# A change to a kernel

A Trainium2 kernel in Tile. Each change is traced through the code before it is run; then its result is given, and at the end why.

## The inputs

From the reference program:

~~~python
D_MODEL = 1024
BATCH = 1
SEQ = 256
DEPTH = 2
D_FF = 2816
NORM_EPS = 1e-6
FFN_RES_WEIGHT = 0.5
GM_WIDTH = 512
GM_GROUPS = 4
GM_CHUNK = 128
RET_HEADS = 4
RET_DK = 64
RET_DV = 128
RET_CHUNK = 128
NSA_HEADS = 8
NSA_KV = 2
NSA_REP = NSA_HEADS // NSA_KV
NSA_DH = 64
CMP_LEN = 32
CMP_STRIDE = 16
CMP_HIDDEN = 128
SLC_BLOCK = 64
N_SELECT = 16
WINDOW = 512
Q_BLOCK = 128
N_NSA_BRANCH = 3
N_MIXERS = 3
MIX_WIDTH = 512
IN_SPLITS = (GM_WIDTH, GM_WIDTH, RET_HEADS * RET_DK, RET_HEADS * RET_DK, RET_HEADS * RET_DV, RET_HEADS * RET_DV, NSA_HEADS * NSA_DH, 6 * NSA_KV * NSA_DH, N_NSA_BRANCH * NSA_HEADS)
D_IN = sum(IN_SPLITS)
BIG = 1e9
NEG = -1e30
kernel_name = 'hybrid_gmlp_retention_nsa_macaron'
_first_inputs = setup_inputs
_narrow_inputs = setup_inputs
~~~

The reference program's inputs, by name, type and shape:

~~~text
x: float32 [1, 256, 1024]
ffn1_norm: float32 [2, 1024]
ffn1_w1: float32 [2, 1024, 5632]
ffn1_w2: float32 [2, 2816, 1024]
mix_norm: float32 [2, 1024]
w_in: float32 [2, 1024, 3864]
gm_ln_g: float32 [2, 512]
gm_ln_b: float32 [2, 512]
gm_ws: float32 [2, 4, 128, 128]
gm_bs: float32 [2, 4, 128]
ret_gn_g: float32 [2, 512]
ret_gn_b: float32 [2, 512]
cmp_pos: float32 [2, 2, 32, 64]
cmp_w1: float32 [2, 2, 2048, 128]
cmp_w2: float32 [2, 2, 128, 64]
w_branch_out: float32 [2, 3, 512, 1024]
w_merge_gate: float32 [2, 1024, 3072]
b_merge_gate: float32 [2, 3072]
w_o: float32 [2, 1024, 1024]
ffn2_norm: float32 [2, 1024]
ffn2_w1: float32 [2, 1024, 5632]
ffn2_w2: float32 [2, 2816, 1024]
final_norm: float32 [1024]
~~~

## The kernel

This version passes the check below. Parts that the changes do not touch are left out, as marked.

~~~python
from contextlib import ExitStack
import concourse.bass as bass
import concourse.tile as tile
from concourse import mybir
from concourse._compat import with_exitstack
F32 = mybir.dt.float32
F32R = mybir.dt.float32r
AF = mybir.ActivationFunctionType
ALU = mybir.AluOpType
AX = mybir.AxisListType
L = 2
D = 1024
T = 256
FF = 2816
NJ = FF // 128
EPS = 1e-6
NEG = -1e30
GC = 0.7978845608028654
GS = 0.21145921592590802
W2_SPLIT = (8, 8, 6)
SLOT = 1024
TB = 6
CMPD = 9.0
G_S = 3.6
G_T = 2.2
CLK = [0]
@with_exitstack
# ... lines 28 to 47 left out
):
    nc = tc.nc
    PSUM = bass.MemoryType.PSUM
    const = ctx.enter_context(tc.tile_pool(name="const", bufs=1))
    ring = ctx.enter_context(tc.tile_pool(name="ring", bufs=1))
    act = ctx.enter_context(tc.tile_pool(name="act", bufs=1))
    ps = ctx.enter_context(tc.tile_pool(name="ps", bufs=1, space=PSUM))
    ctx.enter_context(tc.manual_schedule(engines={mybir.EngineType.PE}))
    uid = [0]
    def nm(s):
        uid[0] += 1
        return f"{s}_{uid[0]}"
    def ctile(shape, src, eng, name, bufs=1):
        t = const.tile(shape, F32, tag=name, name=nm(name), bufs=bufs)
        eng.dma_start(t, src)
        return t
    def s4(dt=F32R):
        return act.tile([128, 4, 256], dt, tag="s4", name=nm("s4"), bufs=12)
    def x8(tag, dt=F32R):
        return act.tile([128, 8, 256], dt, tag=tag, name=nm(tag), bufs=2)
    def t2(tag="t2", bufs=TB):
        return act.tile([128, 512], F32, tag=tag, name=nm(tag), bufs=bufs)
    def small(n, tag="small", bufs=24):
        return act.tile([128, n], F32, tag=tag, name=nm(tag), bufs=bufs)
    def pmm():
        return ps.tile([128, 512], F32, tag="mm", name=nm("mm"), bufs=3)
    def psc():
        return ps.tile([128, 512], F32, tag="sc", name=nm("sc"), bufs=3)
    def pso():
        return ps.tile([128, 512], F32, tag="o", name=nm("o"), bufs=2)
    V = nc.vector
    S = nc.scalar
    G = nc.gpsimd
    clk = [0.0]
    sides = []
    def mm(o, lhsT, rhs, start, stop):
        nc.tensor.matmul(o, lhsT=lhsT, rhs=rhs, start=start, stop=stop)
        n = 1
        for d in rhs.shape[1:]:
            n *= d
        if lhsT.dtype == F32R:
            clk[0] += max(n / 2400.0, 0.107) + 0.0025
        else:
            clk[0] += max(4 * n / 2400.0, 0.214)
    def transpose(o, i):
        nc.tensor.transpose(o, i, ident)
        clk[0] += 0.109
    class Side:
        def __init__(self, gen):
            self.gen, self.wake, self.done = gen, clk[0], False
        def ready(self):
            w_ = self.wake
            return w_() if callable(w_) else clk[0] >= w_
        def step(self):
            try:
                d = next(self.gen)
                self.wake = d if callable(d) else clk[0] + d
            except StopIteration:
                self.done = True
                sides.remove(self)
    def side(gen):
        sd = Side(gen)
        sides.append(sd)
        return sd
    def run_sides():
        for sd in list(sides):
            if not sd.done and sd.ready():
                sd.step()
    def finish(cond):
        while not cond():
            n = 0
            for sd in list(sides):
                if cond():
                    return
                if not sd.done and (not callable(sd.wake) or sd.wake()):
                    sd.step()
                    n += 1
            assert n
    woff = [0]
    def piece(kn, n, cuts=1, between=None):
        raw = ring.tile([128, SLOT], F32, tag="raw", name=nm("raw"), bufs=3)
        hi = ring.tile([128, SLOT], F32R, tag="hi", name=nm("hi"), bufs=4)
        lo = ring.tile([128, SLOT], F32R, tag="lo", name=nm("lo"), bufs=4)
        o, m = woff[0], kn * n
        woff[0] += 128 * m
        src = w[o:o + 128 * m].rearrange("(p f) -> p f", p=128)
        for c in range(cuts):
            if between:
                between(c)
            s_ = slice(c * m // cuts, (c + 1) * m // cuts)
            nc.sync.dma_start(raw[:, s_], src[:, s_])
            S.copy(hi[:, s_], raw[:, s_])
            V.tensor_tensor(out=lo[:, s_], in0=raw[:, s_], in1=hi[:, s_].bitcast(F32), op=ALU.subtract)
        h3 = hi[:, :m].rearrange("p (k n) -> p k n", n=n)
        l3 = lo[:, :m].rearrange("p (k n) -> p k n", n=n)
        return [(h3[:, k], l3[:, k]) for k in range(kn)]
    def mm_feat(o, wk, ak, first, last):
        n = len(wk)
        for i in range(n):
            wh, wl = wk[i]
            ah, al = ak[i]
            mm(o, lhsT=wh, rhs=ah, start=first and i == 0, stop=False)
            mm(o, lhsT=wh, rhs=al, start=False, stop=False)
            mm(o, lhsT=wl, rhs=ah, start=False, stop=last and i == n - 1)
            yield
    def mm_tok(o, wk, ak, half, first, last):
        n = len(wk)
        t = slice(half * 128, half * 128 + 128)
        for i in range(n):
            wh, wl = wk[i]
            ah, al = ak[i]
            mm(o, lhsT=ah[:, t], rhs=wh, start=first and i == 0, stop=False)
            mm(o, lhsT=ah[:, t], rhs=wl, start=False, stop=False)
            mm(o, lhsT=al[:, t], rhs=wh, start=False, stop=last and i == n - 1)
            yield
    C = {}
    g_norm = ctile([128, 7, 8], norms, nc.sync, "gnorm")
    xall = const.tile([128, 8, 256], F32, tag="x", name="x")
    xs = [xall[:, k] for k in range(8)]
    ones = const.tile([128, 128], F32, tag="ones", name="ones")
    G.memset(ones, 1.0)
    mhalf = const.tile([128, 4], F32, tag="mhalf", name="mhalf")
    G.memset(mhalf, -0.5)
    ident = None
    BF = mybir.dt.bfloat16
    def load_consts():
        C["alibi"] = const.tile([128, 8, 256], BF, tag="alibi", name="alibi")
        for i in range(2):
            tmp = s4(F32)
            nc.sync.dma_start(tmp, c_alibi[:, 4 * i:4 * i + 4])
            G.tensor_copy(C["alibi"][:, 4 * i:4 * i + 4], tmp)
        C["decay"] = ctile([128, 4, 256], c_decay, nc.sync, "decay")
        C["ccmp"] = ctile([128, 2, 2, 4, 2, 16], c_cmp, nc.sync, "ccmp")
        C["vm"] = ctile([128, 8], c_vm, nc.sync, "vm")
    def norm_begin(i):
        st = {"i": i, "n": 0, "q": []}
        if i < 6:
            st["h"], st["l"] = x8("xh"), x8("xl")
            st["a"] = [(st["h"][:, k], st["l"][:, k]) for k in range(8)]
        st["acc"] = act.tile([128, 256], F32, tag="acc", name=nm("acc"), bufs=1)
        return st
    def norm_tile(st, k):
        if st["i"] < 6:
            g = g_norm[:, st["i"], k:k + 1]
            S.activation(st["h"][:, k], xs[k], AF.Copy, scale=g)
            V.scalar_tensor_tensor(st["l"][:, k], xs[k], g, st["h"][:, k].bitcast(F32), op0=ALU.mult, op1=ALU.subtract)
        if st["n"] == 0:
            G.tensor_tensor(out=st["acc"], in0=xs[k], in1=xs[k], op=ALU.mult)
        else:
            q = act.tile([128, 256], F32, tag="sq", name=nm("sq"), bufs=1)
            G.tensor_tensor(out=q, in0=xs[k], in1=xs[k], op=ALU.mult)
            G.tensor_tensor(out=st["acc"], in0=st["acc"], in1=q, op=ALU.add)
        st["n"] += 1
    def norm_end(st, d0=4.0, d1=3.0):
        yield d0
        p = pso()
        for h in range(2):
            mm(p[:, h:h + 1], lhsT=st["acc"][:, h * 128:h * 128 + 128], rhs=ones[:, 0:1], start=True, stop=True)
        c = small(2, "col", 4)
        V.tensor_scalar(c, p[:, 0:2], 1.0 / D, EPS, op0=ALU.mult, op1=ALU.add)
        r = small(2, "rcol", 2)
        G.tensor_tensor(out=r, in0=c, in1=mhalf[:, 0:2], op=ALU.pow)
        dg = t2()[:, 0:256].rearrange("p (a b) -> p a b", a=2)
        for h in range(2):
            V.tensor_scalar(dg[:, h], ident, r[:, h:h + 1], None, op0=ALU.mult)
        yield d1
        q = pso()
        mm(q[:, 0:256], lhsT=ones, rhs=dg.rearrange("p a b -> p (a b)"), start=True, stop=True)
        R = act.tile([128, 256], F32, tag="R", name=nm("R"), bufs=2)
        V.tensor_copy(R, q[:, 0:256])
        st["r"], st["R"] = r, R
        for f in st["q"]:
            f()
    def when_scaled(st, f):
        if "R" in st:
            f()
        else:
            st["q"].append(f)
    def scaled(st):
        return lambda: "R" in st
    def x_update(d, p, nst):
        n = p.shape[-1] // 256
        xv = xall[:, d:d + n].rearrange("p a b -> p (a b)")
        V.scalar_tensor_tensor(xv, p, 0.5, xv, op0=ALU.mult, op1=ALU.add)
        for k in range(d, d + n):
            norm_tile(nst, k)
    def ffn(st, nxt, first=False, at4=None):
        hs = []
        t4 = []
        def evac(j, p):
            R2 = st["R"][:, None, :].to_broadcast([128, 2, 256])
            if j % 4 == 0:
                t4[:] = [s4(), s4()]
            h4, l4 = t4
            t, u = t2(), t2()
            t3 = t.rearrange("p (a b) -> p a b", a=2)
            V.tensor_tensor(out=t3, in0=p.rearrange("p (a b) -> p a b", a=2), in1=R2, op=ALU.mult)
            S.activation(u[:, 0:256], t[:, 0:256], AF.Silu)
            V.tensor_tensor(out=u[:, 256:512], in0=u[:, 0:256], in1=t[:, 256:512], op=ALU.mult)
            S.copy(h4[:, j % 4], u[:, 256:512])
            V.tensor_tensor(out=l4[:, j % 4], in0=u[:, 256:512], in1=h4[:, j % 4].bitcast(F32), op=ALU.subtract)
            hs.append((h4[:, j % 4], l4[:, j % 4]))
        for j in range(NJ):
            if j == 4 and at4:
                at4()
            p = pmm()
            for half in range(2):
                if first and j == 0 and half == 0:
                    def xload(c):
                        nc.sync.dma_start(xall[:, 2 * c:2 * c + 2], x[:, 2 * c:2 * c + 2])
                        for k in (2 * c, 2 * c + 1):
                            norm_tile(st, k)
                    wk = piece(8, 128, 4, xload)
                else:
                    wk = piece(8, 128)
                yield from mm_feat(p[:, half * 256:half * 256 + 256], wk, st["a"], True, True)
            when_scaled(st, lambda j=j, p=p: evac(j, p))
        if len(hs) < NJ:
            finish(scaled(st))
        nst = norm_begin(nxt)
        for d in range(8):
            if d % 2 == 0 or d == 7:
                p = pmm()
            o = p[:, d % 2 * 256:d % 2 * 256 + 256]
            k = 0
            for n in W2_SPLIT:
                wk = piece(n, 128)
                yield from mm_feat(o, wk, hs[k:k + n], k == 0, k + n == NJ)
                k += n
            if d >= 6:
                x_update(d, o, nst)
            elif d % 2:
                x_update(d - 1, p, nst)
        side(norm_end(nst))
        return nst
    def gelu2(z, o, n):
        q = t2()[:, :n]
        S.activation(q, z, AF.Square, scale=GS)
        V.scalar_tensor_tensor(q, q, 1.0, z, op0=ALU.add, op1=ALU.mult)
        S.activation(q, q, AF.Tanh, scale=GC)
        V.scalar_tensor_tensor(o, q, 1.0, z, op0=ALU.add, op1=ALU.mult)
    def params(l):
        P = {}
        P["lng"] = ctile([128, 2, 512], lnp[l:l + 1].to_broadcast([128, 2, 512]), nc.sync, "lng")
        P["bsb"] = ctile([128, 4, 128], bs[l:l + 1].to_broadcast([128, 4, 128]), nc.sync, "bsb")
        P["wt"] = ctile([128, 4, 128], wst[:, l], nc.sync, "wt")
        P["w2c"] = ctile([128, 192], cw2[:, l], nc.sync, "w2c")
        P["pos"] = ctile([128, 2, 16], cpos[:, l], nc.sync, "pos")
        P["gnc"] = ctile([128, 2, 4], gn[:, l], nc.sync, "gnc")
        P["bm"] = ctile([128, 24], bmg[:, l], nc.sync, "bm")
        V.tensor_scalar(P["bm"], P["bm"], 0.5, None, op0=ALU.mult)
        for g in range(4):
            G.tensor_tensor(out=P["wt"][:, g], in0=P["wt"][:, g], in1=tri, op=ALU.mult)
        return P
    def mixer(l, st, nxt, P):
        a = st["a"]
        lng, bsb, wt, w2c, pos, gnc, bm = (P[k] for k in ("lng", "bsb", "wt", "w2c", "pos", "gnc", "bm"))
# ... lines 305 to 311 left out
        QS = x8("xh").rearrange("p (g j) t -> p g j t", g=2)
        tb = x8("xl", F32)
        QZa = tb[:, 0:4].rearrange("p (b v) t -> p b v t", b=2)
        QZ = [QZa[:, b] for b in range(2)]
        kTr = [tb[:, 4], tb[:, 5]]
        vr = [tb[:, 6:8].rearrange("p a b -> p (a b)"), t2("vr2", 1)]
# ... lines 318 to 323 left out
        vls = s4(F32).rearrange("p a b -> p (a b)")
        gus = s4(F32).rearrange("p a b -> p (a b)")
        VZ = [s4().rearrange("p a b -> p (a b)").rearrange("p (k b c d) -> p k b c d", k=2, b=2, c=4) for _ in range(2)]
        for z in VZ:
            G.memset(z.bitcast(F32)[:, :, :, 1:3], 0.0)
        KS = [act.tile([128, 2, 528], F32R, tag=f"ks{i}", name=nm("ks"), bufs=1) for i in range(2)]
        for z in KS:
            G.memset(z.bitcast(F32)[:, :, 0:16], 0.0)
        HX = act.tile([128, 4, 2, 16], F32, tag="hx", name=nm("hx"), bufs=1)
        G.memset(HX, 0.0)
        VC = t2("vc", 1).rearrange("p (j c) -> p j c", j=4)
        yh, yl, ms = {}, {}, []
        ev = set()
        def has(*names):
            return lambda: all(n in ev for n in names)
        def mirror(t, lo, hi):
            f = t.bitcast(F32)
            nc.scalar.dma_start(f[64:128, 0, lo:hi], f[0:64, 0, lo:hi])
            nc.scalar.dma_start(f[0:64, 1, lo:hi], f[64:128, 1, lo:hi])
        def split_k(src, lo, hi):
            for v in range(2):
                s_ = slice(v * 64, v * 64 + 64)
                S.copy(KS[0][s_, v, lo:hi], src(v)[s_])
                V.tensor_tensor(out=KS[1][s_, v, lo:hi], in0=src(v)[s_], in1=KS[0][s_, v, lo:hi].bitcast(F32), op=ALU.subtract)
            for t in KS:
                mirror(t, lo, hi)
        cT = t2()
        def compress():
# ... lines 352 to 358 left out
            for i in range(2):
                X = t2()
# ... lines 361 to 367 left out
            for i in range(2):
                yield CMPD if i == 0 else 1.0
                p = psc()
                for k in range(16):
                    mm(p[:, 0:30], lhsT=c1[2 * i + k // 8][:, k % 8], rhs=Xs[i][:, k].rearrange("p v n -> p (v n)"), start=k == 0, stop=k == 15)
                h = small(64, "hid", 2)
                V.tensor_copy(h[:, 0:30], p[:, 0:30])
                gelu2(h[:, 0:30], h[:, 32:62], 30)
                hid.append(h[:, 32:62])
            for v in range(2):
                V.tensor_scalar(HX[:, :, v, 0:15], hid[1][:, None, v * 15:v * 15 + 15].to_broadcast([128, 4, 15]), 0.5, None, op0=ALU.mult)
            yield 5.0
            p = psc()
            mm(p[:, 0:30], lhsT=w2c[:, 0:128], rhs=hid[0], start=True, stop=True)
            kc = small(32, "hid", 2)
            V.tensor_scalar(kc[:, 0:30], p[:, 0:30], 0.5, None, op0=ALU.mult)
            split_k(lambda v: kc[:, v * 15:v * 15 + 15], 0, 15)
            p = psc()
            mm(p[:, 0:64], lhsT=HX.rearrange("p j g n -> p (j g n)"), rhs=w2c[:, 128:192], start=True, stop=True)
            V.tensor_tensor(out=VC.rearrange("p j (g d) -> p (j g) d", d=64), in0=p[:, None, 0:64].to_broadcast([128, 8, 64]),
                            in1=vm[:, :, None].to_broadcast([128, 8, 64]), op=ALU.mult)
            ev.add("cmp")
        gate = []
        os, scs = {}, {}
        def unit(qt, g):
            qs = slice(qt * 128, qt * 128 + 128)
            nk = 128 * (qt + 1)
            if g == 0:
                scs[qt] = act.tile([128, 128], F32, tag="scc", name=nm("scc"), bufs=2)
# ... lines 397 to 399 left out
            for j in range(4):
# ... lines 401 to 416 left out
                Pt = act.tile([128, 2, 256], F32, tag="P", name=nm("P"), bufs=5)
# ... lines 418 to 435 left out
            if g == 0:
                os[qt] = pso()
            o = os[qt]
            banks = [(b, kb) for b in range(2) for kb in range(qt + 1)]
            PT = {}
            def pv(n):
                b, kb = banks[n]
                ph, pl = PT.pop(n)
                vh, vl_ = (VZ[i][:, kb, b, 2 * g:2 * g + 2].rearrange("p c d -> p (c d)") for i in range(2))
                mm(o, lhsT=vh, rhs=ph, start=g == 0 and n == 0, stop=False)
                mm(o, lhsT=vl_, rhs=ph, start=False, stop=False)
                mm(o, lhsT=vh, rhs=pl, start=False, stop=False)
            for n, (b, kb) in enumerate(banks):
# ... lines 449 to 451 left out
                ph = act.tile([128, 512], F32R, tag="ph", name=nm("ph"), bufs=2)
                pl = act.tile([128, 512], F32R, tag="pl", name=nm("pl"), bufs=1)
# ... lines 454 to 461 left out
        def cmp_branch(qt):
# ... lines 463 to 478 left out
            p = psc()
            transpose(p[:, 0:128], sc)
            ct = act.tile([128, 128], F32, tag="sct", name=nm("sct"), bufs=1)
# ... lines 482 to 491 left out
        def attention():
            yield has("cmp", "q", "kz", "v")
            yield 4.0
            for qt in range(2):
                for g in range(2):
                    side(unit(qt, g))
                    yield has(f"s{qt}{g}")
                side(cmp_branch(qt))
        def retention():
            yield has("qr", "kr")
            yield 2.0
            AT = []
            for b in range(2):
                for jb in range(2):
                    ni = 256 - 128 * jb
                    p = psc()
# ... lines 508 to 517 left out
            for it in range(2):
                o = pso()
# ... lines 520 to 537 left out
                p = psc()
                y = t2()
                ts_ = slice(it * 128, it * 128 + 128)
                for h in range(4):
# ... lines 542 to 553 left out
        u2 = {}
        vl = []
        def gv_evac(pv):
            for h in range(2):
                z = t2()
                V.tensor_scalar(z, pv[h], st["r"][:, h:h + 1], None, op0=ALU.mult)
                v2 = vls[:, 512 * h:512 * h + 512]
                gelu2(z, v2, 512)
                stt = small(6, "bn", 2)
                mv = small(2)
                V.bn_stats(stt, v2)
                V.bn_aggr(mv, stt)
                rs = small(2)
                V.tensor_scalar(rs[:, 0:1], mv[:, 1:2], 4 * EPS, None, op0=ALU.add)
                G.tensor_tensor(out=rs[:, 1:2], in0=rs[:, 0:1], in1=mhalf[:, 0:1], op=ALU.pow)
                V.tensor_scalar(v2, v2, mv[:, 0:1], rs[:, 1:2], op0=ALU.subtract, op1=ALU.mult)
                G.tensor_tensor(out=v2, in0=v2, in1=lng[:, 0], op=ALU.mult)
                G.tensor_tensor(out=v2, in0=v2, in1=lng[:, 1], op=ALU.add)
                vl.append(v2)
        def gmlp(g, z):
            yield lambda: 0 in yh
            yield 2.5
            q = psc()
            for n in range(2):
                mm(q[:, n * 128:n * 128 + 128], lhsT=vl[n][:, g * 128:g * 128 + 128], rhs=wt[:, g], start=True, stop=True)
            y = t2()
            V.tensor_tensor(out=y[:, 0:256].rearrange("p (n t) -> p n t", n=2), in0=q[:, 0:256].rearrange("p (n t) -> p n t", n=2),
                            in1=bsb[:, g:g + 1].to_broadcast([128, 2, 128]), op=ALU.add)
            V.scalar_tensor_tensor(y[:, 256:512], y[:, 0:256], 0.5, z, op0=ALU.mult, op1=ALU.mult)
            S.copy(yh[0][:, g], y[:, 256:512])
            V.tensor_tensor(out=yl[0][:, g], in0=y[:, 256:512], in1=yh[0][:, g].bitcast(F32), op=ALU.subtract)
            ev.add(f"ya{g}")
# ... lines 586 to 588 left out
        def feat(n, f):
            for j in range(0, n, 2):
                p = pmm()
                for i in range(2):
                    wk = piece(8, 128)
                    yield from mm_feat(p[:, i * 256:i * 256 + 256], wk, a, True, True)
                when_scaled(st, lambda j=j, p=p: f(j, p.rearrange("p (a b) -> p a b", a=2)))
        def R2():
            return st["R"][:, None, :].to_broadcast([128, 2, 256])
        def tok(nc_, n, f):
            pv = [pmm(), pmm()]
            cuts = (3, 3, 2) if n > 256 else (4, 4)
            for c in range(nc_):
                k = 0
                for m in cuts:
                    wk = piece(m, n)
                    for h in range(2):
                        yield from mm_tok(pv[h][:, c * n:c * n + n], wk, a[k:k + m], h, k == 0, k + m == 8)
                    k += m
            when_scaled(st, lambda: f(pv))
        def f_c(i, o):
            V.tensor_tensor(out=cT.rearrange("p (a b) -> p a b", a=2), in0=o, in1=R2(), op=ALU.mult)
            ev.add("cT")
        def f_qr(j, o):
            for v in range(2):
                s_ = slice(v * 64, v * 64 + 64)
                V.tensor_tensor(out=QZa[s_, :, v], in0=o[s_], in1=R2()[s_], op=ALU.mult)
            ev.add("qr")
        def f_k(j, o):
            kf = t2()
            V.tensor_tensor(out=kf.rearrange("p (a b) -> p a b", a=2), in0=o, in1=R2(), op=ALU.mult)
            split_k(lambda v: kf, 16, 528)
            ev.add("kz")
        def f_v(pv):
            for h in range(2):
                t = t2()
                V.tensor_scalar(t[:, 0:280], pv[h][:, 0:280], st["r"][:, h:h + 1], None, op0=ALU.mult)
                t4 = t[:, 0:256].rearrange("p (b c d) -> p b c d", b=2, c=2)
                for b in range(2):
                    S.copy(VZ[0][:, h, b, 0:4:3], t4[:, b])
                    V.tensor_tensor(out=VZ[1][:, h, b, 0:4:3], in0=t4[:, b], in1=VZ[0][:, h, b, 0:4:3].bitcast(F32), op=ALU.subtract)
                gt = small(24, "gate", 2)
                S.activation(gt, t[:, 256:280], AF.Tanh, scale=0.5)
                V.tensor_scalar(gt, gt, 0.5, 0.5, op0=ALU.mult, op1=ALU.add)
                gate.append(gt.rearrange("p (h b) -> p h b", b=3))
            ev.add("v")
        def f_q(j, o):
            qf = t2()
            q3 = qf.rearrange("p (a b) -> p a b", a=2)
            V.scalar_tensor_tensor(q3, o, 0.125, R2(), op0=ALU.mult, op1=ALU.mult)
            ql = act.tile([128, 2, 256], F32R, tag="ql", name=nm("ql"), bufs=1)
            for v in range(2):
                s_ = slice(v * 64, v * 64 + 64)
                S.copy(QS[s_, v, j:j + 2], q3[s_])
                V.tensor_tensor(out=ql[s_], in0=q3[s_], in1=QS[s_, v, j:j + 2].bitcast(F32), op=ALU.subtract)
            f = QS.bitcast(F32)
            nc.scalar.dma_start(f[64:128, 0, j:j + 2], ql.bitcast(F32)[0:64])
            nc.scalar.dma_start(f[0:64, 1, j:j + 2], ql.bitcast(F32)[64:128])
            if j == 2:
                ev.add("q")
        def f_kr(b, o):
            V.tensor_tensor(out=tb[:, 4:6], in0=o, in1=R2(), op=ALU.mult)
            ev.add("kr")
        def f_vr(pv):
            for h in range(2):
                V.tensor_scalar(vr[h], pv[h], st["r"][:, h:h + 1], None, op0=ALU.mult)
            ev.add("vr")
        def f_g(j, o):
            z, t = t2(), t2()
            V.tensor_tensor(out=z.rearrange("p (a b) -> p a b", a=2), in0=o, in1=R2(), op=ALU.mult)
            S.activation(t, z, AF.Tanh, scale=0.5)
            V.scalar_tensor_tensor(sg[:, j:j + 2].rearrange("p a b -> p (a b)"), t, 1.0, z, op0=ALU.add, op1=ALU.mult)
            if j == 2:
                ev.add("sg")
        def f_u(g, o):
            z = t2()
            V.tensor_tensor(out=z.rearrange("p (a b) -> p a b", a=2), in0=o, in1=R2(), op=ALU.mult)
            gu = gus[:, 256 * g:256 * g + 512]
            gelu2(z, gu, 512)
            side(gmlp(g, gu[:, 0:256]))
            side(gmlp(g + 1, gu[:, 256:512]))
        yield from feat(2, f_c)
        yield from feat(2, f_k)
        yield from tok(1, 280, f_v)
        yield from feat(4, f_q)
        yield from tok(2, 256, gv_evac)
        yield from feat(2, f_qr)
        yield from feat(2, f_kr)
        yield from tok(2, 256, f_vr)
        yield from feat(4, f_g)
        yield from feat(4, f_u)
        def gates(idx):
            p = pmm()
            for n, i in enumerate(idx):
                wk = piece(8, 128)
                yield from mm_feat(p[:, n * 256:n * 256 + 256], wk, a, True, True)
            t = t2("tg", 2)
            V.tensor_tensor(out=t.rearrange("p (a b) -> p a b", a=2), in0=p.rearrange("p (a b) -> p a b", a=2), in1=R2(), op=ALU.mult)
            for n, i in enumerate(idx):
                h = t[:, n * 256:n * 256 + 256]
                S.activation(h, h, AF.Tanh, scale=0.5, bias=bm[:, i:i + 1])
            return t
        def outs(pairs, wks):
            p = pmm()
            for n, (b, d) in enumerate(pairs):
                yield from mm_feat(p[:, n * 256:n * 256 + 256], wks[n], [(yh[b][:, k], yl[b][:, k]) for k in range(4)], True, True)
            return p
# ... lines 696 to 711 left out
        def split_mix(d, n):
            src = mv_[d // 4][:, d % 4 * 256:(d % 4 + n) * 256]
            h = mx_["h"][:, d:d + n].rearrange("p a b -> p (a b)")
            S.copy(h, src)
            V.tensor_tensor(out=mx_["l"][:, d:d + n].rearrange("p a b -> p (a b)"), in0=src, in1=h.bitcast(F32), op=ALU.subtract)
# ... lines 717 to 744 left out
        mh, ml = mx_["h"], mx_["l"]
        nst = norm_begin(nxt)
        for d in range(8):
            if d % 2 == 0 or d == 7:
                p = pmm()
            wk = piece(8, 128)
            o = p[:, d % 2 * 256:d % 2 * 256 + 256]
            yield from mm_feat(o, wk, [(mh[:, k], ml[:, k]) for k in range(8)], True, True)
            if d >= 6:
                x_update(d, o, nst)
            elif d % 2:
                x_update(d - 1, p, nst)
        side(norm_end(nst))
        return nst
    def drive(gen):
        while True:
            try:
                next(gen)
            except StopIteration as e:
                return e.value
            run_sides()
    sq3 = None
    st = norm_begin(0)
    sq3 = const.tile([128, 2, 128], F32, tag="sq3", name="sq3")
    ident, tri = sq3[:, 0, :], sq3[:, 1, :]
    pr = [None]
    first = True
    for l in range(L):
        if l == 0:
            def after_x():
                pass
            g = ffn(st, 1, True, lambda: (load_consts(), pr.__setitem__(0, params(0))))
            started = [False]
            def run():
                r = None
                n = 0
                while True:
                    try:
                        next(g)
                    except StopIteration as e:
                        return e.value
                    if n == 0:
                        nc.sync.dma_start(sq3, c_sq)
                        side(norm_end(st, 1.0, 3.0))
                    n += 1
                    run_sides()
            st = run()
        else:
            st = drive(ffn(st, 3 * l + 1, False, lambda: pr.__setitem__(0, params(l))))
        st = drive(mixer(l, st, 3 * l + 2, pr[0]))
        st = drive(ffn(st, 3 * l + 3))
    finish(scaled(st))
    CLK[0] = clk[0]
    for k in range(8):
        t = t2()
        V.scalar_tensor_tensor(t[:, 0:256], xs[k], g_norm[:, 6, k:k + 1], st["R"], op0=ALU.mult, op1=ALU.mult)
        nc.sync.dma_start(out[:, k], t[:, 0:256])
def _lay_out(inp):
# ... lines 803 to 805 left out
    parts = []
    def put(m, kn):
        n = m.shape[1]
        for k in range(0, m.shape[0], kn * 128):
            b = m[k:k + kn * 128].reshape(-1, 128, n)
            parts.append(b.transpose(1, 0, 2).reshape(-1))
    def put_w2(m):
        for d in range(8):
            k = 0
            for n in W2_SPLIT:
                put(m[k * 128:(k + n) * 128, d * 128:(d + 1) * 128], n)
                k += n
    def put_w1(m):
        for j in range(NJ):
            put(m[:, j * 128:(j + 1) * 128], 8)
            put(m[:, FF + j * 128:FF + (j + 1) * 128], 8)
    for l in range(L):
        put_w1(a["ffn1_w1"][l])
        put_w2(a["ffn1_w2"][l])
        wi = a["w_in"][l]
# ... lines 826 to 832 left out
        for j in range(4):
            put(q[:, :, j].reshape(D, 128), 8)
        for c in range(2):
            put(wi[:, 512 + c * 256:768 + c * 256], 4)
        for c in range(4):
            put(wi[:, 1024 + c * 128:1152 + c * 128], 8)
        for c in range(2):
            put(wi[:, 1536 + c * 256:1792 + c * 256], 4)
        for c in range(4):
            put(wi[:, 2048 + c * 128:2176 + c * 128], 8)
        for c in range(4):
            put(wi[:, c * 128:c * 128 + 128], 8)
# ... lines 845 to 847 left out
        def put_gate(c):
            put(a["w_merge_gate"][l][:, c * 128:c * 128 + 128], 8)
# ... lines 850 to 882 left out
    sq = np.zeros((128, 2, 128), f)
# ... lines 884 to 897 left out
    for qt in range(2):
# ... lines 899 to 908 left out
_ORDER = ["w", "x", "norms", "gn", "bmg", "lnp", "bs", "wst", "cw1", "cw2", "cpos", "c_sq", "c_alibi", "c_decay", "c_cmp", "c_vm"]
def kernel(**inputs):
# ... lines 911 to 916 left out
    for name in _ORDER:
        v = laid[name]
        arrays[f"in_{name}_dram"] = v
        args.append(nc.dram_tensor(f"in_{name}_dram", v.shape, mybir.dt.from_np(v.dtype), kind="ExternalInput").ap())
    args.append(nc.dram_tensor("out_0_dram", (128, 8, T), F32, kind="ExternalOutput").ap())
# ... lines 922 to 927 left out
~~~

## The check

Each version is built for the chip and then run in the instruction-level simulator with its race detector on. The run must end, and the outputs must be finite and agree with the reference within bounds. A version can fail by a data race, a semaphore race, a deadlock, NaN or inf, wrong values, a read of memory that it has not written, or a refusal by the build. The simulator fills memory that was never written with NaN and refuses most reads of bytes that still belong to an earlier tile. Tile gives a tile its slot at its first write; tiles of one tag take their slots in the order in which the code first writes them, while other ready work may be reordered; a deadlock over slots is found when the kernel is built. The race detector takes semaphore waits and drains, with what follows from them, as order. Queue order serves between TensorE's matmuls and transposes, except in the row-tile case below; on another engine it does not order a compute instruction's write after an earlier compute instruction's read, whatever the distance. It also counts as data races, when nothing orders them, two engines on one PSUM bank and 32-partition quadrant, reads included; two matmuls from different row tiles of one tiling mode into one bank and quadrant; and two Pool instructions in which different Q7 cores both read or both write the same 16 partitions, the cores being counted from each operand's start partition. A wait on an engine's compute instruction covers its earlier compute instructions. Most reads of SBUF or PSUM bytes last written under another tensor's name are refused, padding included.

## Change 1, to the kernel above

~~~diff
--- before.py
+++ after.py
@@ -21,9 +21,17 @@
 SLOT = 1024
 TB = 6
 CMPD = 9.0
-G_S = 3.6
-G_T = 2.2
+G_S = 5.5
+G_T = 3.0
 CLK = [0]
+AHEAD = 2
+PLO = 4
+def _pieces():
+    w1 = [(8, 128)] * (2 * NJ)
+    w2 = [(k, 128) for k in W2_SPLIT] * 8
+    win = [(8, 128)] * 4 + [(3, 280), (3, 280), (2, 280)] + [(8, 128)] * 8 + [(4, 256)] * 8 + [(8, 128)] * 8
+    merge = [(8, 128)] * (24 + 8 + 4)
+    return (w1 + w2 + win + merge + [(8, 128)] * 8 + w1 + w2) * L
 @with_exitstack
 def tile_hybrid_block(
     ctx: ExitStack,
@@ -70,11 +78,13 @@
     def small(n, tag="small", bufs=24):
         return act.tile([128, n], F32, tag=tag, name=nm(tag), bufs=bufs)
     def pmm():
-        return ps.tile([128, 512], F32, tag="mm", name=nm("mm"), bufs=3)
+        return ps.tile([128, 512], F32, tag="mm", name=nm("mm"), bufs=2)
     def psc():
         return ps.tile([128, 512], F32, tag="sc", name=nm("sc"), bufs=3)
     def pso():
-        return ps.tile([128, 512], F32, tag="o", name=nm("o"), bufs=2)
+        return ps.tile([128, 512], F32, tag="o", name=nm("o"), bufs=1)
+    def pms():
+        return ps.tile([128, 512], F32, tag="ms", name=nm("ms"), bufs=2)
     V = nc.vector
     S = nc.scalar
     G = nc.gpsimd
@@ -124,7 +134,11 @@
                     n += 1
             assert n
     woff = [0]
-    def piece(kn, n, cuts=1, between=None):
+    specs = _pieces()
+    pool_lo = [0]
+    queue = []
+    def issue(cuts=1, between=None):
+        kn, n = specs[len(queue)]
         raw = ring.tile([128, SLOT], F32, tag="raw", name=nm("raw"), bufs=3)
         hi = ring.tile([128, SLOT], F32R, tag="hi", name=nm("hi"), bufs=4)
         lo = ring.tile([128, SLOT], F32R, tag="lo", name=nm("lo"), bufs=4)
@@ -137,10 +151,22 @@
             s_ = slice(c * m // cuts, (c + 1) * m // cuts)
             nc.sync.dma_start(raw[:, s_], src[:, s_])
             S.copy(hi[:, s_], raw[:, s_])
-            V.tensor_tensor(out=lo[:, s_], in0=raw[:, s_], in1=hi[:, s_].bitcast(F32), op=ALU.subtract)
+            e = G if pool_lo[0] and len(queue) % pool_lo[0] == 0 else V
+            e.tensor_tensor(out=lo[:, s_], in0=raw[:, s_], in1=hi[:, s_].bitcast(F32), op=ALU.subtract)
         h3 = hi[:, :m].rearrange("p (k n) -> p k n", n=n)
         l3 = lo[:, :m].rearrange("p (k n) -> p k n", n=n)
-        return [(h3[:, k], l3[:, k]) for k in range(kn)]
+        queue.append([(h3[:, k], l3[:, k]) for k in range(kn)])
+    used = [0]
+    def piece(kn, n, cuts=1, between=None):
+        if between:
+            issue(cuts, between)
+        i = used[0]
+        while len(queue) < len(specs) and len(queue) <= i + AHEAD:
+            issue()
+        used[0] += 1
+        assert specs[i] == (kn, n)
+        r, queue[i] = queue[i], None
+        return r
     def mm_feat(o, wk, ak, first, last):
         n = len(wk)
         for i in range(n):
@@ -150,6 +176,11 @@
             mm(o, lhsT=wh, rhs=al, start=False, stop=False)
             mm(o, lhsT=wl, rhs=ah, start=False, stop=last and i == n - 1)
             yield
+    def mm_pair(os_, wks, ak):
+        n = len(ak)
+        for i0, i1 in ((0, n - 2), (n - 2, n)):
+            for o, wk in zip(os_, wks):
+                yield from mm_feat(o, wk[i0:i1], ak[i0:i1], i0 == 0, i1 == n)
     def mm_tok(o, wk, ak, half, first, last):
         n = len(wk)
         t = slice(half * 128, half * 128 + 128)
@@ -161,14 +192,18 @@
             mm(o, lhsT=al[:, t], rhs=wh, start=False, stop=last and i == n - 1)
             yield
     C = {}
-    g_norm = ctile([128, 7, 8], norms, nc.sync, "gnorm")
+    g_norm = const.tile([128, 7, 8], F32, tag="gnorm", name="gnorm")
+    nc.scalar.dma_start(g_norm, norms)
     xall = const.tile([128, 8, 256], F32, tag="x", name="x")
     xs = [xall[:, k] for k in range(8)]
     ones = const.tile([128, 128], F32, tag="ones", name="ones")
     G.memset(ones, 1.0)
     mhalf = const.tile([128, 4], F32, tag="mhalf", name="mhalf")
     G.memset(mhalf, -0.5)
-    ident = None
+    S.activation(mhalf[:, 2:4], mhalf[:, 0:2], AF.Copy)
+    wp = pso()
+    for i in range(8):
+        nc.tensor.matmul(wp[:, 0:128], lhsT=ones, rhs=ones, start=True, stop=True)
     BF = mybir.dt.bfloat16
     def load_consts():
         C["alibi"] = const.tile([128, 8, 256], BF, tag="alibi", name="alibi")
@@ -191,31 +226,38 @@
             g = g_norm[:, st["i"], k:k + 1]
             S.activation(st["h"][:, k], xs[k], AF.Copy, scale=g)
             V.scalar_tensor_tensor(st["l"][:, k], xs[k], g, st["h"][:, k].bitcast(F32), op0=ALU.mult, op1=ALU.subtract)
+        last = st["n"] == 7
         if st["n"] == 0:
             G.tensor_tensor(out=st["acc"], in0=xs[k], in1=xs[k], op=ALU.mult)
         else:
-            q = act.tile([128, 256], F32, tag="sq", name=nm("sq"), bufs=1)
-            G.tensor_tensor(out=q, in0=xs[k], in1=xs[k], op=ALU.mult)
-            G.tensor_tensor(out=st["acc"], in0=st["acc"], in1=q, op=ALU.add)
+            q = act.tile([128, 256], F32, tag="sq", name=nm("sq"), bufs=2)
+            if last or st["i"] == 0:
+                S.activation(q, xs[k], AF.Square)
+            else:
+                G.tensor_tensor(out=q, in0=xs[k], in1=xs[k], op=ALU.mult)
+            (V if last else G).tensor_tensor(out=st["acc"], in0=st["acc"], in1=q, op=ALU.add)
         st["n"] += 1
-    def norm_end(st, d0=4.0, d1=3.0):
+    def norm_end(st, d0=3.0, d1=2.5):
         yield d0
-        p = pso()
+        p = pms()
         for h in range(2):
             mm(p[:, h:h + 1], lhsT=st["acc"][:, h * 128:h * 128 + 128], rhs=ones[:, 0:1], start=True, stop=True)
-        c = small(2, "col", 4)
+        c = small(2, "col", 2)
         V.tensor_scalar(c, p[:, 0:2], 1.0 / D, EPS, op0=ALU.mult, op1=ALU.add)
         r = small(2, "rcol", 2)
         G.tensor_tensor(out=r, in0=c, in1=mhalf[:, 0:2], op=ALU.pow)
         dg = t2()[:, 0:256].rearrange("p (a b) -> p a b", a=2)
-        for h in range(2):
-            V.tensor_scalar(dg[:, h], ident, r[:, h:h + 1], None, op0=ALU.mult)
+        V.tensor_tensor(out=dg, in0=ident[:, None, :].to_broadcast([128, 2, 128]), in1=r[:, :, None].to_broadcast([128, 2, 128]), op=ALU.mult)
         yield d1
-        q = pso()
+        q = pms()
         mm(q[:, 0:256], lhsT=ones, rhs=dg.rearrange("p a b -> p (a b)"), start=True, stop=True)
-        R = act.tile([128, 256], F32, tag="R", name=nm("R"), bufs=2)
-        V.tensor_copy(R, q[:, 0:256])
-        st["r"], st["R"] = r, R
+        st["r"] = r
+        if st["i"] < 6:
+            R = act.tile([128, 256], F32, tag="R", name=nm("R"), bufs=2)
+            V.tensor_copy(R, q[:, 0:256])
+            st["R"] = R
+        else:
+            st["R"] = q[:, 0:256]
         for f in st["q"]:
             f()
     def when_scaled(st, f):
@@ -241,7 +283,11 @@
             h4, l4 = t4
             t, u = t2(), t2()
             t3 = t.rearrange("p (a b) -> p a b", a=2)
-            V.tensor_tensor(out=t3, in0=p.rearrange("p (a b) -> p a b", a=2), in1=R2, op=ALU.mult)
+            if isinstance(p, tuple):
+                for n in range(2):
+                    V.tensor_tensor(out=t3[:, n], in0=p[n][:, 0:256], in1=st["R"], op=ALU.mult)
+            else:
+                V.tensor_tensor(out=t3, in0=p.rearrange("p (a b) -> p a b", a=2), in1=R2, op=ALU.mult)
             S.activation(u[:, 0:256], t[:, 0:256], AF.Silu)
             V.tensor_tensor(out=u[:, 256:512], in0=u[:, 0:256], in1=t[:, 256:512], op=ALU.mult)
             S.copy(h4[:, j % 4], u[:, 256:512])
@@ -251,7 +297,13 @@
             if j == 4 and at4:
                 at4()
             p = pmm()
+            if j == 0 and not first:
+                wks = [piece(8, 128), piece(8, 128)]
+                p = (p, psc())
+                yield from mm_pair([p[0][:, 0:256], p[1][:, 0:256]], wks, st["a"])
             for half in range(2):
+                if j == 0 and not first:
+                    break
                 if first and j == 0 and half == 0:
                     def xload(c):
                         nc.sync.dma_start(xall[:, 2 * c:2 * c + 2], x[:, 2 * c:2 * c + 2])
@@ -367,7 +419,7 @@
                 Xs.append(X4)
             for i in range(2):
                 yield CMPD if i == 0 else 1.0
-                p = psc()
+                p = pms()
                 for k in range(16):
                     mm(p[:, 0:30], lhsT=c1[2 * i + k // 8][:, k % 8], rhs=Xs[i][:, k].rearrange("p v n -> p (v n)"), start=k == 0, stop=k == 15)
                 h = small(64, "hid", 2)
@@ -377,12 +429,12 @@
             for v in range(2):
                 V.tensor_scalar(HX[:, :, v, 0:15], hid[1][:, None, v * 15:v * 15 + 15].to_broadcast([128, 4, 15]), 0.5, None, op0=ALU.mult)
             yield 5.0
-            p = psc()
+            p = pms()
             mm(p[:, 0:30], lhsT=w2c[:, 0:128], rhs=hid[0], start=True, stop=True)
             kc = small(32, "hid", 2)
             V.tensor_scalar(kc[:, 0:30], p[:, 0:30], 0.5, None, op0=ALU.mult)
             split_k(lambda v: kc[:, v * 15:v * 15 + 15], 0, 15)
-            p = psc()
+            p = pms()
             mm(p[:, 0:64], lhsT=HX.rearrange("p j g n -> p (j g n)"), rhs=w2c[:, 128:192], start=True, stop=True)
             V.tensor_tensor(out=VC.rearrange("p j (g d) -> p (j g) d", d=64), in0=p[:, None, 0:64].to_broadcast([128, 8, 64]),
                             in1=vm[:, :, None].to_broadcast([128, 8, 64]), op=ALU.mult)
@@ -434,6 +486,8 @@
             ev.add(f"s{qt}{g}")
             yield 2.5
             if g == 0:
+                if qt == 1:
+                    yield has("yc0")
                 os[qt] = pso()
             o = os[qt]
             banks = [(b, kb) for b in range(2) for kb in range(qt + 1)]
@@ -476,7 +530,7 @@
                             in1=gate[qt][:, :, 0].rearrange("p (g j) -> p g j", g=2), op=ALU.mult)
             V.tensor_tensor(out=s3, in0=s3, in1=sm[:, :, None].to_broadcast([128, 8, 16]), op=ALU.mult)
             yield 5.0
-            p = psc()
+            p = pms()
             transpose(p[:, 0:128], sc)
             ct = act.tile([128, 128], F32, tag="sct", name=nm("sct"), bufs=1)
             S.copy(ct, p[:, 0:128])
@@ -504,7 +558,7 @@
             for b in range(2):
                 for jb in range(2):
                     ni = 256 - 128 * jb
-                    p = psc()
+                    p = pms()
                     p3 = p[:, 0:2 * ni].rearrange("p (h i) -> p h i", h=2)
                     mm(p3, lhsT=kTr[b][:, jb * 128:jb * 128 + 128], rhs=QZ[b][:, :, jb * 128:256], start=True, stop=True)
                     A3 = ATs[b].rearrange("p a b -> p (a b)")[:, 512 * jb:512 * jb + 2 * ni].rearrange("p (h i) -> p h i", h=2)
@@ -516,7 +570,7 @@
             for k in (1, 0):
                 yh[k], yl[k] = s4(), s4()
             for it in range(2):
-                o = pso()
+                o = pms()
                 for h in range(4):
                     for jb in range(it + 1):
                         mm(o[:, h * 128:h * 128 + 128], lhsT=AT[2 * (h // 2) + jb][:, h % 2, (it - jb) * 128:(it - jb) * 128 + 128],
@@ -535,7 +589,7 @@
                     V.tensor_scalar(yn[:, h * 128:h * 128 + 128], o[:, h * 128:h * 128 + 128], mv3[:, h, 0:1], rs[:, 4 + h:5 + h],
                                     op0=ALU.subtract, op1=ALU.mult)
                 yield 7.0
-                p = psc()
+                p = pms()
                 y = t2()
                 ts_ = slice(it * 128, it * 128 + 128)
                 for h in range(4):
@@ -553,27 +607,35 @@
             ev.update(("yb", "yalloc"))
         u2 = {}
         vl = []
-        def gv_evac(pv):
-            for h in range(2):
-                z = t2()
-                V.tensor_scalar(z, pv[h], st["r"][:, h:h + 1], None, op0=ALU.mult)
-                v2 = vls[:, 512 * h:512 * h + 512]
-                gelu2(z, v2, 512)
-                stt = small(6, "bn", 2)
-                mv = small(2)
-                V.bn_stats(stt, v2)
-                V.bn_aggr(mv, stt)
-                rs = small(2)
-                V.tensor_scalar(rs[:, 0:1], mv[:, 1:2], 4 * EPS, None, op0=ALU.add)
-                G.tensor_tensor(out=rs[:, 1:2], in0=rs[:, 0:1], in1=mhalf[:, 0:1], op=ALU.pow)
-                V.tensor_scalar(v2, v2, mv[:, 0:1], rs[:, 1:2], op0=ALU.subtract, op1=ALU.mult)
-                G.tensor_tensor(out=v2, in0=v2, in1=lng[:, 0], op=ALU.mult)
-                G.tensor_tensor(out=v2, in0=v2, in1=lng[:, 1], op=ALU.add)
-                vl.append(v2)
+        zs = {}
+        def gv_evac(c):
+            def f(p):
+                if c == 0:
+                    zs[0], zs[1] = t2(), t2()
+                for h in range(2):
+                    V.tensor_scalar(zs[h][:, c * 256:c * 256 + 256], p[:, h * 256:h * 256 + 256], st["r"][:, h:h + 1], None, op0=ALU.mult)
+                if c:
+                    for h in range(2):
+                        gv_norm(h, zs[h])
+            return f
+        def gv_norm(h, z):
+            v2 = vls[:, 512 * h:512 * h + 512]
+            gelu2(z, v2, 512)
+            stt = small(6, "bn", 2)
+            mv = small(2)
+            V.bn_stats(stt, v2)
+            V.bn_aggr(mv, stt)
+            rs = small(2)
+            V.tensor_scalar(rs[:, 0:1], mv[:, 1:2], 4 * EPS, None, op0=ALU.add)
+            G.tensor_tensor(out=rs[:, 1:2], in0=rs[:, 0:1], in1=mhalf[:, 0:1], op=ALU.pow)
+            V.tensor_scalar(v2, v2, mv[:, 0:1], rs[:, 1:2], op0=ALU.subtract, op1=ALU.mult)
+            G.tensor_tensor(out=v2, in0=v2, in1=lng[:, 0], op=ALU.mult)
+            G.tensor_tensor(out=v2, in0=v2, in1=lng[:, 1], op=ALU.add)
+            vl.append(v2)
         def gmlp(g, z):
             yield lambda: 0 in yh
             yield 2.5
-            q = psc()
+            q = pms()
             for n in range(2):
                 mm(q[:, n * 128:n * 128 + 128], lhsT=vl[n][:, g * 128:g * 128 + 128], rhs=wt[:, g], start=True, stop=True)
             y = t2()
@@ -589,25 +651,36 @@
         def feat(n, f):
             for j in range(0, n, 2):
                 p = pmm()
-                for i in range(2):
-                    wk = piece(8, 128)
-                    yield from mm_feat(p[:, i * 256:i * 256 + 256], wk, a, True, True)
+                if f is f_c:
+                    p = (p[:, 0:256], psc()[:, 0:256])
+                    wks = [piece(8, 128), piece(8, 128)]
+                    yield from mm_pair(p, wks, a)
+                    when_scaled(st, lambda p=p: f_c(0, p))
+                    return
+                else:
+                    for i in range(2):
+                        wk = piece(8, 128)
+                        yield from mm_feat(p[:, i * 256:i * 256 + 256], wk, a, True, True)
                 when_scaled(st, lambda j=j, p=p: f(j, p.rearrange("p (a b) -> p a b", a=2)))
         def R2():
             return st["R"][:, None, :].to_broadcast([128, 2, 256])
-        def tok(nc_, n, f):
-            pv = [pmm(), pmm()]
-            cuts = (3, 3, 2) if n > 256 else (4, 4)
-            for c in range(nc_):
-                k = 0
-                for m in cuts:
-                    wk = piece(m, n)
-                    for h in range(2):
-                        yield from mm_tok(pv[h][:, c * n:c * n + n], wk, a[k:k + m], h, k == 0, k + m == 8)
-                    k += m
-            when_scaled(st, lambda: f(pv))
+        def tok(cuts, n, f):
+            wk = []
+            for m in cuts:
+                wk += piece(m, n)
+            if n > 256:
+                for h in range(2):
+                    p = pmm() if h else psc()
+                    yield from mm_tok(p[:, 0:n], wk, a, h, True, True)
+                    when_scaled(st, lambda h=h, p=p: f(h, p))
+            else:
+                p = pmm()
+                for h in range(2):
+                    yield from mm_tok(p[:, h * n:h * n + n], wk, a, h, True, True)
+                when_scaled(st, lambda: f(p))
         def f_c(i, o):
-            V.tensor_tensor(out=cT.rearrange("p (a b) -> p a b", a=2), in0=o, in1=R2(), op=ALU.mult)
+            for n in range(2):
+                V.tensor_tensor(out=cT[:, n * 256:n * 256 + 256], in0=o[n], in1=st["R"], op=ALU.mult)
             ev.add("cT")
         def f_qr(j, o):
             for v in range(2):
@@ -619,19 +692,19 @@
             V.tensor_tensor(out=kf.rearrange("p (a b) -> p a b", a=2), in0=o, in1=R2(), op=ALU.mult)
             split_k(lambda v: kf, 16, 528)
             ev.add("kz")
-        def f_v(pv):
-            for h in range(2):
-                t = t2()
-                V.tensor_scalar(t[:, 0:280], pv[h][:, 0:280], st["r"][:, h:h + 1], None, op0=ALU.mult)
-                t4 = t[:, 0:256].rearrange("p (b c d) -> p b c d", b=2, c=2)
-                for b in range(2):
-                    S.copy(VZ[0][:, h, b, 0:4:3], t4[:, b])
-                    V.tensor_tensor(out=VZ[1][:, h, b, 0:4:3], in0=t4[:, b], in1=VZ[0][:, h, b, 0:4:3].bitcast(F32), op=ALU.subtract)
-                gt = small(24, "gate", 2)
-                S.activation(gt, t[:, 256:280], AF.Tanh, scale=0.5)
-                V.tensor_scalar(gt, gt, 0.5, 0.5, op0=ALU.mult, op1=ALU.add)
-                gate.append(gt.rearrange("p (h b) -> p h b", b=3))
-            ev.add("v")
+        def f_v(h, p):
+            t = t2()
+            V.tensor_scalar(t[:, 0:280], p[:, 0:280], st["r"][:, h:h + 1], None, op0=ALU.mult)
+            t4 = t[:, 0:256].rearrange("p (b c d) -> p b c d", b=2, c=2)
+            for b in range(2):
+                S.copy(VZ[0][:, h, b, 0:4:3], t4[:, b])
+                V.tensor_tensor(out=VZ[1][:, h, b, 0:4:3], in0=t4[:, b], in1=VZ[0][:, h, b, 0:4:3].bitcast(F32), op=ALU.subtract)
+            gt = small(24, "gate", 2)
+            S.activation(gt, t[:, 256:280], AF.Tanh, scale=0.5)
+            V.tensor_scalar(gt, gt, 0.5, 0.5, op0=ALU.mult, op1=ALU.add)
+            gate.append(gt.rearrange("p (h b) -> p h b", b=3))
+            if h:
+                ev.add("v")
         def f_q(j, o):
             qf = t2()
             q3 = qf.rearrange("p (a b) -> p a b", a=2)
@@ -649,10 +722,13 @@
         def f_kr(b, o):
             V.tensor_tensor(out=tb[:, 4:6], in0=o, in1=R2(), op=ALU.mult)
             ev.add("kr")
-        def f_vr(pv):
-            for h in range(2):
-                V.tensor_scalar(vr[h], pv[h], st["r"][:, h:h + 1], None, op0=ALU.mult)
-            ev.add("vr")
+        def f_vr(c):
+            def f(p):
+                for h in range(2):
+                    V.tensor_scalar(vr[h][:, c * 256:c * 256 + 256], p[:, h * 256:h * 256 + 256], st["r"][:, h:h + 1], None, op0=ALU.mult)
+                if c:
+                    ev.add("vr")
+            return f
         def f_g(j, o):
             z, t = t2(), t2()
             V.tensor_tensor(out=z.rearrange("p (a b) -> p a b", a=2), in0=o, in1=R2(), op=ALU.mult)
@@ -669,12 +745,14 @@
             side(gmlp(g + 1, gu[:, 256:512]))
         yield from feat(2, f_c)
         yield from feat(2, f_k)
-        yield from tok(1, 280, f_v)
+        yield from tok((3, 3, 2), 280, f_v)
         yield from feat(4, f_q)
-        yield from tok(2, 256, gv_evac)
         yield from feat(2, f_qr)
         yield from feat(2, f_kr)
-        yield from tok(2, 256, f_vr)
+        for c in range(2):
+            yield from tok((4, 4), 256, f_vr(c))
+        for c in range(2):
+            yield from tok((4, 4), 256, gv_evac(c))
         yield from feat(4, f_g)
         yield from feat(4, f_u)
         def gates(idx):
@@ -744,14 +822,22 @@
             t_prev = t_next
         mh, ml = mx_["h"], mx_["l"]
         nst = norm_begin(nxt)
+        mk = [(mh[:, k], ml[:, k]) for k in range(8)]
         for d in range(8):
             if d % 2 == 0 or d == 7:
                 p = pmm()
-            wk = piece(8, 128)
-            o = p[:, d % 2 * 256:d % 2 * 256 + 256]
-            yield from mm_feat(o, wk, [(mh[:, k], ml[:, k]) for k in range(8)], True, True)
+            if d != 1:
+                o = p[:, d % 2 * 256:d % 2 * 256 + 256]
+            if d == 0:
+                p = (p[:, 0:256], psc()[:, 0:256])
+                yield from mm_pair(p, [piece(8, 128), piece(8, 128)], mk)
+            elif d > 1:
+                yield from mm_feat(o, piece(8, 128), mk, True, True)
             if d >= 6:
                 x_update(d, o, nst)
+            elif d == 1:
+                x_update(0, p[0], nst)
+                x_update(1, p[1], nst)
             elif d % 2:
                 x_update(d - 1, p, nst)
         side(norm_end(nst))
@@ -785,20 +871,25 @@
                         return e.value
                     if n == 0:
                         nc.sync.dma_start(sq3, c_sq)
-                        side(norm_end(st, 1.0, 3.0))
+                        side(norm_end(st, 9.5, 2.5))
                     n += 1
                     run_sides()
             st = run()
         else:
             st = drive(ffn(st, 3 * l + 1, False, lambda: pr.__setitem__(0, params(l))))
+        pool_lo[0] = PLO
         st = drive(mixer(l, st, 3 * l + 2, pr[0]))
+        pool_lo[0] = 0
         st = drive(ffn(st, 3 * l + 3))
     finish(scaled(st))
     CLK[0] = clk[0]
-    for k in range(8):
+    R2 = st["R"][:, None, :].to_broadcast([128, 2, 256])
+    for k in range(0, 8, 2):
         t = t2()
-        V.scalar_tensor_tensor(t[:, 0:256], xs[k], g_norm[:, 6, k:k + 1], st["R"], op0=ALU.mult, op1=ALU.mult)
-        nc.sync.dma_start(out[:, k], t[:, 0:256])
+        for n in range(2):
+            S.activation(t[:, n * 256:n * 256 + 256], xs[k + n], AF.Copy, scale=g_norm[:, 6, k + n:k + n + 1])
+        V.tensor_tensor(out=t.rearrange("p (a b) -> p a b", a=2), in0=t.rearrange("p (a b) -> p a b", a=2), in1=R2, op=ALU.mult)
+        nc.sync.dma_start(out[:, k:k + 2], t.rearrange("p (a b) -> p a b", a=2))
 def _lay_out(inp):
     import numpy as np
     f = np.float32
@@ -832,12 +923,12 @@
         q = wi[:, 2560:3072].reshape(D, 2, 4, 64)
         for j in range(4):
             put(q[:, :, j].reshape(D, 128), 8)
-        for c in range(2):
-            put(wi[:, 512 + c * 256:768 + c * 256], 4)
         for c in range(4):
             put(wi[:, 1024 + c * 128:1152 + c * 128], 8)
         for c in range(2):
             put(wi[:, 1536 + c * 256:1792 + c * 256], 4)
+        for c in range(2):
+            put(wi[:, 512 + c * 256:768 + c * 256], 4)
         for c in range(4):
             put(wi[:, 2048 + c * 128:2176 + c * 128], 8)
         for c in range(4):
~~~

### Trace

1. The diff, hunk by hunk.
   - Constants: `G_S`, `G_T` rise; `AHEAD = 2`, `PLO = 4` and `_pieces()` are new.
   - PSUM tags: `mm` goes 3 to 2, `o` 2 to 1, and a new `ms` has 2; `sc` stays 3.
   - `piece` splits into `issue` (raw/hi/lo tiles, in `specs` order) and a consumer that looks ahead; some `lo` subtractions go to Pool.
   - `mm_pair` is added.
   - `g_norm` loads on the Activation queue; `mhalf[:, 2:4]` gets a warm-up copy; eight warm-up matmuls go to `wp = pso()`.
   - `norm_tile`: `sq` has 2 slots, Square sometimes on ScalarE, last add on VectorE.
   - `norm_end`: `pms`, one broadcast multiply for `dg`, `R` left in PSUM for `i == 6`, defaults 3.0 and 2.5.
   - `ffn`: tuple `p` for `j == 0` when not `first`.
   - Mixer: `psc`/`pso` become `pms` in several sides; `unit` waits for `yc0` before the second `pso`.
   - `gv_evac`, `f_vr`, `f_v`, `f_c`, `feat`, `tok` are reshaped; gv moves after vr; the output projection pairs d = 0 and 1.
   - Driver: `norm_end(st, 9.5, 2.5)` for the first norm; `pool_lo` toggled; the final loop takes two tiles per trip. `_lay_out` moves gv after vr.

2. PSUM space. Each tile is [128, 512] fp32, one 2 KiB bank. 2 + 3 + 1 + 2 = 8 banks, and the Trainium skill's PSUM page gives 8 per partition. It fits exactly.

3. Piece order against `_pieces()`. The ffn takes 44 pieces of (8,128), then 8 times (8, 8, 6). The mixer takes 2 + 2 pieces, (3,3,2) by 280, then 4 + 2 + 2 of (8,128), then 4 + 4 of (4,256), then 4 + 4 of (8,128). These match `win`. The layout now puts q, 1024.., 1536.., 512.., then 2048.., which is the order f_q, f_qr, f_kr, f_vr, gv, f_g. Merge pieces lie partly in left-out lines, but the printed gates take (8,128). No mismatch shows.

4. Ring slots under lookahead. Serving piece i issues up to i + 2. For `tok((3, 3, 2), 280, ...)` the three calls i, i+1, i+2 issue up to i+4, whose `hi` needs the slot of i (4 slots), before the matmuls on i are traced. Is that a cycle? The matmuls on i need only pieces i to i+2, and the write of i+4 waits for them without holding anything they need; ScalarE and VectorE are not under `manual_schedule`. No cycle arises here.

5. Start-up writes. `ones` is set by `G.memset(ones, 1.0)` before the warm-up matmuls; `wp` is never read, so its slot is freed after them. `mhalf[:, 0:2]` is written before the copy reads it. `ident` is bound to `sq3` before any generator runs, and `nc.sync.dma_start(sq3, c_sq)` is traced before `norm_end` reads it. Each read has its writer.

6. The first ffn, with the `mm` tag. Every `j` takes `p = pmm()`. With `first` true the tuple branch is skipped, so j = 0, 1, 2 each use one `mm` bank. There are 2 slots. A bank is freed by `evac(j, p)`, which reads `p` and `R2`. `when_scaled` runs it at once only if `"R" in st`; otherwise it is appended to `st["q"]` and traced when `norm_end` sets `R`. Question: is `R`'s matmul traced before the first matmul of j = 2?

7. Clock arithmetic for that question. The weights are F32R and rhs is [128, 256]: max(256/2400, 0.107) + 0.0025 = 0.1095 per matmul. One `mm_feat` trip is three matmuls, 0.3285. One half has 8 trips and one j has 16, i.e. 5.256. The warm-up matmuls bypass `mm` and add nothing.
   - Trip 1: clk = 0.3285; `n == 0`, so the side is made with wake 0.3285 and `run_sides()` steps it at once. It yields `d0` = 9.5, wake = 9.8285.
   - Trip 16 (end of j = 0): clk = 5.256. No `R`; evac(0) is queued.
   - Trip 17: j = 1 writes the second `mm` slot.
   - Trip 30: clk = 9.855, past 9.8285. The side emits two fp32 matmuls at 0.214 each; clk = 10.283. It yields `d1` = 2.5, wake = 12.783.
   - Trip 32 (end of j = 1): clk = 10.94. Still no `R`. The generator is resumed inside the next `next(g)`: evac(1) is queued and j = 2 calls `pmm()`.
   - Trip 33: the first matmul of j = 2 is traced at clk 10.94, still below 12.783.
   - Trip 38: 10.94 + 6 × 0.3285 = 12.911, the first value past 12.783. Only now is `mm(q[:, 0:256], lhsT=ones, ...)` traced, then `V.tensor_copy(R, q[:, 0:256])`, then the queued evac(0) and evac(1).

8. What this means for slots. TensorE is under `tc.manual_schedule(engines={mybir.EngineType.PE})`, so its stream keeps the traced order: trips 33 to 38 of j = 2 stand before the `R` matmul. The first write of j = 2's bank needs an `mm` slot. Both are held, by j = 0 and j = 1. The earlier is freed after evac(0), whose multiply by `R` needs `V.tensor_copy(R, ...)`, which needs the `R` matmul, which stands behind the blocked write in the same stream. That closes a cycle. Reordering on VectorE or ScalarE cannot help, since none of their ready work frees an `mm` bank.

9. Check against the version before. There `mm` had 3 slots and the first norm used 1.0 and 3.0: R was traced at about 4.9, within j = 0. The new 9.5 + 2.5, plus the 0.428 of the column matmuls, exceeds the two-bank span of 10.512 µs. Could some other tag hold j = 2? `psc()` is reached only under `not first`. No.

10. Later ffns and mixers. With defaults 3.0 and 2.5, R comes a little past 5.5; j = 0 (or f_c) holds one `mm` and one `sc` bank, and the next pair the second `mm`. `R` is traced early in that second pair, before a third `mm` is needed. No second cycle appears there.

11. New operands. The final multiply reads `t` in SBUF and `R2` in PSUM, one PSUM input, which the Trainium skill's PSUM page allows VectorE. Pool's `lo` subtraction touches SBUF only, all from partition 0. `f_c` with `o[n]` takes one PSUM operand per instruction. In the output projection `p[0]` has width 256, so `x_update` takes n = 1. These close.

12. Side banks. `unit` with `qt == 1` waits for `yc0` before taking the single `o` slot. When the reads in `cmp_branch` occur is left out, so nothing is concluded from it.

13. Weighing. The cycle of step 8 lies in the first ffn, holds on every schedule that keeps TensorE's traced order, and involves slots, so the build should find it before any simulation. The rest of the change closes where its lines are printed. The forecast is a deadlock over the `mm` banks at j = 2.

Verdict before the run: it deadlocks (chance of passing: 4 in 100).

### Result

The version deadlocked.

~~~text
DeadlockException: Deadlock detected!
Tile ks_1506_10239 (needed by I-10241, InstMemset from kernel.py::383) is waiting for a slot of tag 'ks0' of pool 'act' (bufs=1); all of that tag's slots are held by ks_348_2455.
Tile ks_1507_10240 (needed by I-10242, InstMemset from kernel.py::383) is waiting for a slot of tag 'ks1' of pool 'act' (bufs=1); all of that tag's slots are held by ks_349_2456.
Tile hx_1508_10243 (needed by I-10244, InstMemset from kernel.py::385) is waiting for a slot of tag 'hx' of pool 'act' (bufs=1); all of that tag's slots are held by hx_350_2459.
Tile mm_36_285 (needed by I-292, InstMatmult from kernel.py::94) is waiting for a slot of tag 'mm' of pool 'ps' (bufs=2); all of that tag's slots are held by mm_25_215, mm_5_90.
Tile hi_55_375 (needed by I-378, InstTensorCopy from kernel.py::153) is waiting for a slot of tag 'hi' of pool 'ring' (bufs=4); all of that tag's slots are held by hi_27_217, hi_30_247, hi_38_287, hi_49_337.
Tile raw_78_504 (needed by I-507, InstDMACopy from kernel.py::152) is waiting for a slot of tag 'raw' of pool 'ring' (bufs=3); all of that tag's slots are held by raw_54_374, raw_57_404, raw_75_474.
Tile lng_1225_8238 (needed by I-8239, InstDMACopy from kernel.py::70) is waiting for a slot of tag 'lng' of pool 'const' (bufs=1); all of that tag's slots are held by lng_67_454.
Tile bsb_1226_8240 (needed by I-8241, InstDMACopy from kernel.py::70) is waiting for a slot of tag 'bsb' of pool 'const' (bufs=1); all of that tag's slots are held by bsb_68_456.
Tile wt_1227_8242 (needed by I-8243, InstDMACopy from kernel.py::70) is waiting for a slot of tag 'wt' of pool 'const' (bufs=1); all of that tag's slots are held by wt_69_458.
Tile w2c_1228_8244 (needed by I-8245, InstDMACopy from kernel.py::70) is waiting for a slot of tag 'w2c' of pool 'const' (bufs=1); all of that tag's slots are held by w2c_70_460.
[cut]
~~~

## Trying a fix

Steps 6 to 8 found it: `mm_36_285`, needed by matmult I-292, is j = 2's bank, and `mm_5_90` and `mm_25_215` are those of j = 0 and 1. The shown `ks`, `hx`, `hi`, `raw` and parameter waits follow; the list is cut. `norm_end(st, 9.5, 2.5)` must trace `R` before trip 33.

~~~diff
--- before.py
+++ after.py
@@ -872,5 +872,5 @@
                     if n == 0:
                         nc.sync.dma_start(sq3, c_sq)
-                        side(norm_end(st, 9.5, 2.5))
+                        side(norm_end(st, 6.5, 2.5))
                     n += 1
                     run_sides()
~~~

With 6.5 the column matmuls come at trip 21, clk 6.8985, then 7.3265 after them; the wake of 9.8265 is passed at trip 29, clk 9.9545. `R` and evac(0) are thus traced inside j = 1, three trips before its end, and j = 2 can obtain a bank. No tile is added. The remaining risk is a hidden second fault in the mixer, such as the unprinted setting of `yc0` or the single `o` slot. Chance of passing: 82 in 100.

The patched version passed the check.

The patched version, not run on a chip, passed the check, so the patch cures the fault for the check. It gives up part of the later wake: the column matmuls are traced at trip 21, not 30. The bound of trip 33 belongs to the bank tags as they stand, where j = 0, 1 and 2 all take `mm` banks; an `sc` bank for j = 1 is another place to mend.

## Why change 1 failed

By the settled behaviour of Tile a tile takes its slot at its first write, and `tc.manual_schedule(engines={mybir.EngineType.PE})` keeps TensorE in traced order. So the matmul that lets a bank be freed has to be traced before the first write that needs one bank more than the tag has. Before the change, three `mm` slots and the delays 1.0 and 3.0 protected these lines.

On a chip. The build stops while the instructions are being ordered, so no program exists and nothing reaches a chip.

The trace in hindsight. The forecast was right, and by the real cause: steps 7 and 8 decided it, and their clock values recount exactly.

Step 9, "R was traced at about 4.9", is false: with 1.0 and 3.0 it is trip 15, clk 5.3555. That is still inside j = 0, which ends one trip later, at about 6.111, since the fp32 R matmul itself adds 0.4267.

Step 10, "R comes a little past 5.5", is false: with no other side running it is about 6.67 after the phase starts (trip 19), still early in the second pair.

Step 4's reading of `tok`, with five pieces on four slots, is borne out: the patched version keeps that lookahead and builds. Step 12 rests on left-out lines, and step 3 partly does; the patched version passed with the `yc0` wait and the piece order as they stand.

To carry over. When TensorE is kept in traced order and a change cuts a PSUM tag's `bufs` or delays the side that frees its tiles, count in traced TensorE order whether the matmul that the freeing waits for comes before the first write that needs one slot more than the tag has.
